# A change to a kernel

A Trainium2 kernel in Tile. Each change is traced through the code before it is run; then its result is given, and at the end why.

## The inputs

From the reference program:

~~~python
D_MODEL = 1024
BATCH = 1
SEQ = 128
DEPTH = 2
DEC_BATCH = 1
DEC_SEQ = 256
PAST_LEN = 128
GRID_W = 64
HEAD_DIM = 64
BRANCH_W = D_MODEL // 2
GLA_HEADS = 4
GLA_DV = BRANCH_W // GLA_HEADS
GLA_DK = GLA_DV // 2
GLA_LOWRANK = 16
GLA_TAU = 16.0
GLA_CHUNK = 32
SWA_Q_HEADS = BRANCH_W // HEAD_DIM
SWA_KV_HEADS = 2
SWA_GROUP = SWA_Q_HEADS // SWA_KV_HEADS
SWA_WINDOW = 128
SWA_BLOCK = 128
NA_HEADS = BRANCH_W // HEAD_DIM
NA_ROWS = 8
NA_COLS = 16
MLP_HIDDEN = 4 * D_MODEL
ROPE_BASE = 10000.0
EPS = 1e-6
Q_BLOCK = 128
SPLIT_SIZES = (
    GLA_HEADS * GLA_DK, GLA_HEADS * GLA_DK, GLA_HEADS * GLA_DV, GLA_HEADS * GLA_DV,
    GLA_LOWRANK, GLA_LOWRANK,
    SWA_Q_HEADS * HEAD_DIM, SWA_KV_HEADS * HEAD_DIM, SWA_KV_HEADS * HEAD_DIM,
    NA_HEADS * HEAD_DIM, NA_HEADS * HEAD_DIM, NA_HEADS * HEAD_DIM,
    D_MODEL, D_MODEL, D_MODEL,
)
IN_W = sum(SPLIT_SIZES)
kernel_name = "hybrid_prefix_diffusion_trunk_step"
~~~

The reference program's inputs, by name, type and shape:

~~~text
x_prompt: float32 [1, 128, 1024]
x_sample: float32 [1, 256, 1024]
state_gla: float32 [1, 2, 2, 4, 64, 128]
cache_swa_k: float32 [1, 2, 128, 2, 64]
cache_swa_v: float32 [1, 2, 128, 2, 64]
cache_na_k: float32 [1, 2, 128, 8, 64]
cache_na_v: float32 [1, 2, 128, 8, 64]
c: float32 [1, 1024]
c_ctx: float32 [1024]
w_mod: float32 [2, 1024, 6144]
b_mod: float32 [2, 6144]
norm1: float32 [2, 1024]
norm2: float32 [2, 1024]
w_in: float32 [2, 1024, 6944]
w_a2_f: float32 [2, 16, 256]
b_a_f: float32 [2, 256]
w_a2_b: float32 [2, 16, 256]
b_a_b: float32 [2, 256]
gla_onorm: float32 [2, 128]
qn_swa: float32 [2, 64]
kn_swa: float32 [2, 64]
sink_swa: float32 [2, 8]
qn_na: float32 [2, 64]
kn_na: float32 [2, 64]
rpb_na: float32 [2, 8, 15, 31]
w_pa: float32 [2, 512, 1024]
w_pb: float32 [2, 512, 1024]
w_pc: float32 [2, 512, 1024]
w_o: float32 [2, 1024, 1024]
w_fc1: float32 [2, 1024, 4096]
w_fc2: float32 [2, 4096, 1024]
~~~

## The kernel

This version passes the check below. Parts that the changes do not touch are left out, as marked.

~~~python
from contextlib import ExitStack
import numpy as np
import concourse.bass as bass
import concourse.tile as tile
from concourse import mybir
from concourse._compat import with_exitstack
F32 = mybir.dt.float32
F32R = mybir.dt.float32r
U8 = mybir.dt.uint8
I32 = mybir.dt.int32
AF = mybir.ActivationFunctionType
ALU = mybir.AluOpType
AX = mybir.AxisListType
D = 1024
KT = 8
T = 384
DEPTH = 2
HID = 4096
EPS = 1e-6
BIG = 1.0e30
LEVELS = (64, 32, 16, 8, 4, 2, 1)
OFF = dict(aq=0, ak=256, av=512, ar=1024, al=1536, bq=1568, bk=2080, bv=2208, cq=2336, ck=2848, cv=3360)
GOFF = dict(a=3872, b=4896, c=5920)
CONDS = ((0, slice(0, 128)), (1, slice(128, 384)))
_PAR = [("c", 16)]
# ... lines 26 to 28 left out
PAR = {}
# ... lines 30 to 33 left out
NPAR = _o
@with_exitstack
def trunk_kernel(ctx: ExitStack, tc: tile.TileContext, A: dict):
    nc = tc.nc
    PSUM = bass.MemoryType.PSUM
    pers = ctx.enter_context(tc.tile_pool(name="pers", bufs=1))
    wpool = ctx.enter_context(tc.tile_pool(name="wpool", bufs=3))
    small = ctx.enter_context(tc.tile_pool(name="small", bufs=4))
    npool = ctx.enter_context(tc.tile_pool(name="npool", bufs=1))
    pmm = ctx.enter_context(tc.tile_pool(name="pmm", bufs=4, space=PSUM))
    pbx = ctx.enter_context(tc.tile_pool(name="pbx", bufs=2, space=PSUM))
    dram = ctx.enter_context(tc.tile_pool(name="dram", bufs=1, space=bass.MemoryType.DRAM))
    def act(out, in_, func=AF.Copy, **kw):
        return nc.scalar.activation(out=out, in_=in_, func=func, **kw)
    def behind(later, earlier):
        tc.add_manual_dep(getattr(later, "ins", later), getattr(earlier, "ins", earlier).name,
                          mybir.DependencyInfo(mybir.DependencyClass.NoSync, mybir.DependencyReason.DATA), reason="issue order")
    def tt(out, a, b, op):
        nc.vector.tensor_tensor(out=out, in0=a, in1=b, op=op)
    def stt(out, a, s, b, op0, op1):
        nc.vector.scalar_tensor_tensor(out=out, in0=a, scalar=s, in1=b, op0=op0, op1=op1)
    def ts(out, a, s1, op0, s2=None, op1=None):
        if op1 is None:
            nc.vector.tensor_scalar(out, a, s1, None, op0=op0)
        else:
            nc.vector.tensor_scalar(out, a, s1, s2, op0=op0, op1=op1)
    def mm(out, lhsT, rhs, start=True, stop=True):
        nc.tensor.matmul(out, lhsT, rhs, start=start, stop=stop)
    def bx2(name):
        return pbx.tile([128, 2, 512], F32, tag="bx", name=name)
    def bank(t, b, shape):
        n = int(np.prod(shape[1:]))
        v = t[0:shape[0], b, 0:n]
        return v if len(shape) == 2 else v.rearrange("p (a b) -> p a b", b=shape[2])
    def bx(shape, name):
        return bank(bx2(name), 0, shape)
    def mid(ap, n):
        p, m = ap.shape
        return ap.rearrange("p (o m) -> p o m", o=1).to_broadcast([p, n, m])
    def last(ap, n):
        p, m = ap.shape
        return ap.rearrange("p (m o) -> p m o", o=1).to_broadcast([p, m, n])
    def load(name, shape, dt=F32):
        t = pers.tile(shape, dt, name=name)
        nc.sync.dma_start(out=t, in_=A[name])
        return t
    par = load("par", [128, NPAR])
    ident = load("ident", [128, 128])
    def P(n):
        return par[:, PAR[n]]
    xt = {}
    def alloc_x(ct):
        return pers.tile([128, T], F32, tag=f"x{ct}", name=f"x{ct}")
    xdram = dram.tile([D, T], F32, name="xdram")
    def load_x(ct, src):
        xt[ct] = alloc_x(ct)
        nc.sync.dma_start(out=xt[ct], in_=src[ct * 128:(ct + 1) * 128, :])
    ones = pers.tile([128, 1], F32, name="ones")
    nc.vector.memset(ones, 1.0)
    sT = pers.tile([128, KT, 32], F32, name="sT")
    nc.gpsimd.memset(sT, 0.0)
    fold = pers.tile([128, 32], F32, name="fold")
    nc.vector.tensor_reduce(out=fold, in_=ident.rearrange("p (b i) -> p i b", i=32), axis=AX.X, op=ALU.add)
    th = small.tile([128, 16], F32, tag="s16", name="th")
    act(th, P("c"), AF.Tanh, scale=0.5)
    stt(th, th, 1.0, P("c"), ALU.add, ALU.mult)
    ts(sT[:, :, 0:2], th.rearrange("p (k c) -> p k c", c=2), 0.5, ALU.mult)
    consts = {}
    def late_consts():
        consts["swam"] = load("swam", [128, 2, T])
        for name, shape in (("lvl", [128, len(LEVELS) * 32]), ("colok", [128, 64])):
            r = wpool.tile([128, 1024], F32, tag="raw", name="mraw", bufs=NRAW)[:, :shape[1]]
            nc.sync.dma_start(out=r, in_=A[name])
            consts[name] = pers.tile(shape, U8, name=name)
            nc.vector.tensor_copy(consts[name], r)
        consts["lvl"] = consts["lvl"].rearrange("p (l t) -> p l t", t=32)
        consts["rope"] = load("rope", [128, 2, 2, 64])
        consts["tb"] = []
        for i in range(2):
            t_ = pers.tile([128, 640], F32, name=f"tb{i}")
            nc.gpsimd.memset(t_, 0.0)
            nc.gpsimd.memset(t_[:, 128:512], -BIG)
            consts["tb"].append(t_)
    def rstd(ss, n, inv):
        xe = small.tile([128, 32], F32, tag="rx", name="rx", bufs=2)[:, :n]
        y = small.tile([128, 32], F32, tag="ry", name="ry", bufs=2)[:, :n]
        t = small.tile([128, 32], F32, tag="rt", name="rt", bufs=2)[:, :n]
        ts(xe, ss, inv, ALU.mult, EPS, ALU.add)
        ts(y.bitcast(I32), xe.bitcast(I32), -0.5, ALU.mult, 1597463007.0, ALU.add)
        for _ in range(3):
            tt(t, y, y, ALU.mult)
            stt(t, t, -0.5, xe, ALU.mult, ALU.mult)
            stt(y, t, 1.5, y, ALU.add, ALU.mult)
        return y
    class Unit:
        alloc = None
        pre = None
        def __init__(self, srcs, comp, split=True, needs=()):
            self.srcs, self.comp, self.split, self.needs = srcs, comp, split, needs
        def load(self):
            if self.alloc:
                self.raw = self.alloc()
            else:
                self.raw = wpool.tile([128, 1024], F32, tag="raw", name="raw", bufs=NRAW)
            for dst, src in self.srcs:
                nc.sync.dma_start(out=dst(self.raw), in_=src)
        def cut(self):
            if not self.split:
                return
            self.hi = wpool.tile([128, 1024], F32R, tag="whi", name="whi", bufs=NHI)
            self.lo = wpool.tile([128, 1024], F32R, tag="wlo", name="wlo", bufs=NHI)
            n = self.n
            act(self.hi[:, :n], self.raw[:, :n])
            tt(self.lo[:, :n], self.raw[:, :n], self.hi[:, :n], ALU.subtract)
    units = []
    def add_unit(srcs, comp, n=1024, split=True, needs=()):
        u = Unit(srcs, comp, split, needs)
        u.n = n
        units.append(u)
    modcol = [pers.tile([128, 48, 2], F32, name=f"modcol{l}") for l in range(DEPTH)]
    a1 = [pers.tile([128, KT, 2], F32, name=f"a1_{l}") for l in range(DEPTH)]
    a2 = [pers.tile([128, KT, 2], F32, name=f"a2_{l}") for l in range(DEPTH)]
    g1 = [pers.tile([128, KT, 2], F32, name=f"g1_{l}") for l in range(DEPTH)]
    mdst = {}
    def mod_cols(l, acc, n, pt, dst, bias):
        for i in range(n):
            nc.tensor.transpose(pt[:, i, :], acc[:, i * 128:(i + 1) * 128], ident)
        v = pt.rearrange("p n (j r) -> p n r j", j=4)[:, :, 0:2, :]
        nc.vector.tensor_reduce(out=dst, in_=v, axis=AX.X, op=ALU.add)
        tt(dst, dst, last(bias, 2), ALU.add)
    def mod_done(l, cc):
        if cc in (3, 9):
            d, n = (a1, f"n1{l}") if cc == 3 else (a2, f"n2{l}")
            stt(d[l], modcol[l][:, 4 * cc - 4:4 * cc + 4, :], 1.0, last(P(n), 2), ALU.add, ALU.mult)
        if cc == 5:
            ts(g1[l], modcol[l][:, 16:24, :], 0.5, ALU.mult)
    class Later:
        needs, pre = (), None
        def __init__(self, comp):
            self.comp = lambda un: comp()
        def load(self):
            pass
        def cut(self):
            pass
    def mod_units(l, cc, alloc, tmp, raw_alloc=None):
        w = A["w_mod"][l].rearrange("(k p) n -> p k n", p=128)
        c4 = slice(4 * cc, 4 * cc + 4)
        out, st = [], {}
        for u in range(4):
            def comp(un, u=u):
                if u == 0:
                    st["acc"] = [alloc(c) for c in range(2)]
                for i in range(2):
                    kt = 2 * u + i
                    wv = un.raw[:, i * 512:(i + 1) * 512]
                    for c in range(2):
                        acc, s_ = st["acc"][c], sT[:, kt, c:c + 1]
                        if kt == 0:
                            ts(acc, wv, s_, ALU.mult)
                        else:
                            stt(acc, wv, s_, acc, ALU.mult, ALU.add)
            src = w[:, 2 * u:2 * u + 2, cc * 512:(cc + 1) * 512]
            un = Unit([(lambda r: r.rearrange("p (k n) -> p k n", k=2), src)], comp, split=False)
            un.n = 1024
            un.alloc = raw_alloc
            out.append(un)
        def total(c):
            if c == 0:
                st["part"] = small.tile([128, 32], F32, tag="part", name="part", bufs=2)
            part = st["part"]
            tr = tmp()
            nc.vector.transpose(tr, st["acc"][c])
            nc.vector.tensor_reduce(out=part[:, 16 * c:16 * c + 16], in_=tr.rearrange("p (b j) -> p b j", j=32), axis=AX.X, op=ALU.add)
            if c == 1:
                pv = part.rearrange("p (c q a) -> p a q c", c=2, a=4)
                ps = bx([128, 4, 2], "md")
                for a in range(4):
                    mm(ps[32 * a:32 * a + 32], fold, pv[:, a])
                tt(modcol[l][:, c4, :], ps, last(P(f"bm{l}")[:, c4], 2), ALU.add)
                mod_done(l, cc)
        for c in range(2):
            out.append(Later(lambda c=c: total(c)))
        return out
    def mod_first(kt, raws, acc_alloc):
        w = A["w_mod"][0].rearrange("(k p) n -> p k n", p=128)
        class U:
            needs, n, pre = (), 0, None
            def load(self):
                self.raw = []
                for s_ in range(2):
                    r = raws(s_)
                    nc.sync.dma_start(out=r, in_=w[:, :, s_ * D + kt * 128:s_ * D + kt * 128 + 128])
                    self.raw.append(r)
            def cut(self):
                pass
            def comp(self, _):
                ps = mdst["first"][:, 0:2, :]
                for s_ in range(2):
                    for k in range(KT):
                        j = k % 4
                        mm(ps[32 * j:32 * j + 32, s_, :], sT[:, k, :], self.raw[s_][:, k, :], k < 4, k >= 4)
                acc = acc_alloc()[:, 0:256]
                act(acc, ps.rearrange("p s n -> p (s n)"))
                pt = mdst["first"][:, 2:4, :]
                m = modcol[0][:, 0:16, :].rearrange("p (s k) c -> p k s c", s=2)[:, kt]
                mod_cols(0, acc, 2, pt, m, P("bm0")[:, 0:16].rearrange("p (s k) -> p k s", s=2)[:, kt])
                stt(a1[0][:, kt, :], m[:, 1, :], 1.0, P("n10")[:, kt:kt + 1].to_broadcast([128, 2]), ALU.add, ALU.mult)
        return U()
    nst = {}
    def norm_acc(ct):
        sq = npool.tile([128, T], F32, tag="nsq", name="nsq", bufs=2)
        act(sq, xt[ct], AF.Square)
        if ct == 0:
            nst["acc"] = npool.tile([128, T], F32, tag="nacc", name="nacc", bufs=1)
            nc.vector.tensor_copy(nst["acc"], sq)
        elif ct < KT - 1:
            tt(nst["acc"], nst["acc"], sq, ALU.add)
        if ct < KT - 2:
            return
        src = nst["acc"] if ct == KT - 2 else sq
        ps = bx([128, 4], "nss")
        for t in range(3):
            mm(ps[:, t:t + 1], src[:, t * 128:(t + 1) * 128], ones)
        if ct == KT - 2:
            nst["ss"] = small.tile([128, 4], F32, tag="nss", name="nsum", bufs=1)
            ts(nst["ss"][:, 0:3], ps[:, 0:3], 1.0 / D, ALU.mult, EPS, ALU.add)
        else:
            nst["ps"] = ps
    hs = {}
    def norm_head():
        n = small.tile([128, 16], F32, tag="nch", name="nch", bufs=1)
        xe, y, xh, t = n[:, 0:3], n[:, 4:7], n[:, 8:11], n[:, 12:15]
        stt(xe, nst["ps"][:, 0:3], 1.0 / D, nst["ss"][:, 0:3], ALU.mult, ALU.add)
        ts(y.bitcast(I32), xe.bitcast(I32), -0.5, ALU.mult, 1597463007.0, ALU.add)
        ts(xh, xe, -0.5, ALU.mult)
        for _ in range(3):
            for c in range(3):
                c1 = slice(c, c + 1)
                stt(t[:, c1], y[:, c1], xh[:, c1], y[:, c1], ALU.mult, ALU.mult)
            stt(y, t, 1.5, y, ALU.add, ALU.mult)
        pr = bx([128, T], "nrs")
        for c in range(3):
            mm(pr[:, c * 128:(c + 1) * 128], y[:, c:c + 1].to_broadcast([128, 128]), ident)
        rs = npool.tile([128, T], F32, tag="nacc", name="nrb", bufs=1)
        act(rs, pr)
        nst["pr"], nst["rs"] = pr, rs
    def new_h():
        hs["hh"] = pers.tile([128, KT, T + 2], F32R, tag="hh", name="hh")
        hs["hl"] = pers.tile([128, KT, T + 2], F32R, tag="hl", name="hl")
    def scaled(ct, sc, sh):
        if ct == 0:
            new_h()
        hh, hl = hs["hh"], hs["hl"]
        for c, s_ in CONDS:
            act(hh[:, ct, s_], xt[ct][:, s_], AF.Copy, scale=sc[:, ct, c:c + 1])
            stt(hl[:, ct, s_], xt[ct][:, s_], sc[:, ct, c:c + 1], hh[:, ct, s_], ALU.mult, ALU.subtract)
        if ct == KT - 1:
            act(hh[:, :, T:], sh)
            tt(hl[:, :, T:], sh, hh[:, :, T:], ALU.subtract)
    def norm_kt(kt, sc, sh, halloc):
        hh, hl = hs["hh"][:, kt, :T], hs["hl"][:, kt, :T]
        u = npool.tile([128, T], F32, tag="nsq", name="nu", bufs=2)
        tt(u, xt[kt], nst["pr"] if kt == 0 else nst["rs"], ALU.mult)
        h = halloc()
        for c, s_ in CONDS:
            act(hh[:, s_], u[:, s_], AF.Identity, scale=sc[:, kt, c:c + 1], bias=sh[:, kt, c:c + 1])
            ts(h[:, s_], u[:, s_], sc[:, kt, c:c + 1], ALU.mult, sh[:, kt, c:c + 1], ALU.add)
        tt(hl, h, hh, ALU.subtract)
    tasks = []
    done = set()
    fronts = set()
    def spawn(name, gen, front=False):
        if front:
            k = 0
            while k < len(tasks) and tasks[k][0] in fronts:
                k += 1
            tasks.insert(k, (name, gen))
            fronts.add(name)
        else:
            tasks.append((name, gen))
    def step(width=None):
        for name, gen in tasks[:width or WIDTH]:
            try:
                next(gen)
            except StopIteration:
                tasks.remove((name, gen))
                done.add(name)
    def drain(names):
        n = 0
        while not all(x in done for x in names):
            step()
            n += 1
            assert n < 100000
# ... lines 327 to 343 left out
    def feat_units(w, c0, nk, xin, evac, first_needs=(), nc_=2, n=T):
# ... lines 345 to 349 left out
        for u in range(nu):
            def comp(un, u=u):
                hh, hl = xin()
                for c in range(nc_):
                    if u == 0:
                        stt_[c] = pmm.tile([128, n], F32, tag="mm", name="mmf")
# ... lines 356 to 371 left out
    def tok_units(l, pieces, evac):
# ... lines 373 to 376 left out
        for u in range(4):
            def comp(un, u=u):
                for t in range(3):
                    if u == 0:
                        stt_[t] = pmm.tile([128, 512], F32, tag="mm", name="mmt")
# ... lines 382 to 402 left out
    def h_in():
        hh, hl = hs["hh"], hs["hl"]
        return (lambda k: hh[:, k, :T]), (lambda k: hl[:, k, :T])
    def z_in():
        hh, hl = hs["hh"], hs["hl"]
        return (lambda k: hh[:, k, :]), (lambda k: hl[:, k, :])
    def x_update(l, ct, ps, gate):
        for c, s in CONDS:
            stt(xt[ct][:, s], ps[:, s], gate[:, ct, c:c + 1], xt[ct][:, s], ALU.mult, ALU.add)
    def mixer(l, mp):
        M = {}
        us = []
        def mt(shape, tag, bufs, name, dt=F32):
            return mp.tile(shape, dt, tag=tag, name=name, bufs=bufs)
        def t2(name, n=512):
            return mt([128, 512], "t2", 4, name)[:, :n]
        def t3(name):
            return mt([128, 770], "t3", 6, name)
        def w25(name):
            return mt([128, 640], "w25", 4, name)
# ... lines 423 to 436 left out
        def new_oT(m):
            M["oTh" + m] = mt([128, 4, T], "oTh", 2, "oTh", F32R)
            M["oTl" + m] = mt([128, 4, T], "oTl", 2, "oTl", F32R)
# ... lines 440 to 469 left out
        def b_norm():
            ss = small.tile([128, 32], F32, tag="ss", name="ss", bufs=2)
# ... lines 472 to 516 left out
        def c_norm(zs, isk):
            ss = small.tile([128, 32], F32, tag="ss", name="ss", bufs=2)
# ... lines 519 to 542 left out
        def attn_prompt(m):
# ... lines 544 to 551 left out
            mx = small.tile([128, 16], F32, tag="mx", name="mx", bufs=2)
            nc.vector.tensor_reduce(out=mx[:, 0:8], in_=s8, axis=AX.X, op=ALU.max)
            sk = P(f"sink{l}")
            if m == "B":
                tt(mx[:, 0:8], mx[:, 0:8], sk, ALU.max)
            ts(mx[:, 8:16], mx[:, 0:8], -1.0, ALU.mult)
            dn = small.tile([128, 16], F32, tag="dn", name="dn", bufs=2)
            prs = [t2("pr").rearrange("p (j k) -> p j k", j=4) for _ in range(2)]
            for i in range(8):
                act(prs[i // 4][:, i % 4, :], s8[:, i, :], AF.Exp, bias=mx[:, 8 + i:9 + i], accum_out=dn[:, i:i + 1])
            if m == "B":
                tt(dn[:, 8:16], sk, mx[:, 0:8], ALU.subtract)
                act(dn[:, 8:16], dn[:, 8:16], AF.Exp)
                tt(dn[:, 0:8], dn[:, 0:8], dn[:, 8:16], ALU.add)
            yield
            nc.vector.reciprocal(dn[:, 0:8], dn[:, 0:8])
            for half, r in halves:
                tt(prs[half], prs[half], last(dn[:, 4 * half:4 * half + 4], 128), ALU.mult)
            yield
            pp = bx2("pp")
# ... lines 572 to 576 left out
            yield
            po = bx([128, 4, 128], "po")
            for j in range(4):
                for half, r in halves:
# ... lines 581 to 585 left out
        def attn_pair(m, j):
            qT = M["qT" + m]
            heads = [j, j + 4] if m == "B" else [2 * j, 2 * j + 1]
            rows = [slice(0, 64), slice(64, 128)]
            if m == "C":
                for tb, h in zip(consts["tb"], heads):
                    stg = t2("stg", 384)
                    rp = A["rpb"]
# ... lines 594 to 597 left out
                                        offset=rp.offset + l * 64 * 3720 + h * 465 + (5 - pr) * 31 + 15,
                                        ap=[[3719, 64], [31, 6], [1, 64]]))
                    nc.vector.copy_predicated(out=tb[:, 128:512].rearrange("p (j c) -> p j c", j=6),
                                              mask=mid(consts["colok"], 6),
                                              data=stg.rearrange("p (j c) -> p j c", j=6))
            scs = [t3("sc").rearrange("p (t k) -> p t k", t=2) for _ in range(2)]
            mxs = [small.tile([128, 4], F32, tag="mx2", name="mx2") for _ in range(2)]
            for t in range(2):
                ps = bx2("ps")
                o = 256 - 128 * t
                for c0, n in ((0, 256), (256, 128)):
                    for i, r in enumerate(rows):
                        kk = M["kTB"][r, 128 + c0:128 + c0 + n] if m == "B" else M["kTC"][r, j, o + c0:o + c0 + n]
                        mm(ps[:, i, c0:c0 + n], qT[r, j, 128 + 128 * t:256 + 128 * t], kk)
                o = 256 - 256 * t
                for i, h in enumerate(heads):
                    bias, floor = ((consts["swam"][:, t, :], P(f"sink{l}")[:, h:h + 1]) if m == "B" else
                                   (consts["tb"][i][:, o:o + T], -3.0e38))
                    nc.vector.tensor_tensor_reduce(out=scs[i][:, t, 0:T], in0=ps[:, i, 0:T], in1=bias, scale=1.0, scalar=floor,
                                                   op0=ALU.add, op1=ALU.max, accum_out=mxs[i][:, t:t + 1])
                if t == 1:
                    done.add(N(f"sc{m}{j}"))
                yield
            for h, sc, mx in zip(heads, scs, mxs):
                dn = small.tile([128, 2], F32, tag="dn2", name="dn2")
                n = T
                if m == "B":
                    n = T + 1
                    nc.vector.tensor_copy(sc[:, :, T:T + 1], P(f"sink{l}")[:, h:h + 1].to_broadcast([128, 2]).rearrange("p (t o) -> p t o", o=1))
                ts(mx[:, 2:4], mx[:, 0:2], -1.0, ALU.mult)
                for t in range(2):
                    act(sc[:, t, 0:n], sc[:, t, 0:n], AF.Exp, bias=mx[:, 2 + t:3 + t], accum_out=dn[:, t:t + 1])
                nc.vector.reciprocal(dn, dn)
                for t in range(2):
                    ts(sc[:, t, 0:T], sc[:, t, 0:T], dn[:, t:t + 1], ALU.mult)
                yield
            pv = []
            for half, (r, h, sc) in enumerate(zip(rows, heads, scs)):
                pT = t3("pT")[:, :768].rearrange("p (c q) -> p c q", c=3)
                pp = bx2("pp")
                for t in range(2):
                    for c in range(3):
                        s = c if (m == "B" or t == 0) else (c + 2) % 3
                        nc.tensor.transpose(pp[:, t, s * 128:(s + 1) * 128], sc[:, t, c * 128:(c + 1) * 128], ident)
                act(pT.rearrange("p c (t q) -> p t c q", t=2), pp[:, :, 0:T].rearrange("p t (c q) -> p t c q", c=3))
                pv.append((r, 64 * half if m == "B" else 64 * h, pT))
                yield
            po = bx([128, 256], "po")
            for c in range(3):
                for r, o, pT in pv:
                    mm(po[r, :], M["v" + m][:, 1 + c, o:o + 64], pT[:, c, :], c == 0, c == 2)
            act(M["oTh" + m][:, j, 128:T], po)
            tt(M["oTl" + m][:, j, 128:T], po, M["oTh" + m][:, j, 128:T], ALU.subtract)
            yield
        def gla_pre():
            ps = bx([128, T], "pal")
            alr = t2("alr", T)
            nc.vector.tensor_copy(alr.rearrange("p (t i r) -> p t i r", t=3, i=4),
                                  M["al"].rearrange("p t (o r) -> p t o r", o=1).to_broadcast([128, 3, 4, 32]))
            for t in range(3):
                nc.tensor.transpose(ps[:, t * 128:(t + 1) * 128], alr[:, t * 128:(t + 1) * 128], ident)
# ... lines 659 to 664 left out
            FP = mt([128, 2, 2, T], "qTB", 1, "FP")
            pz = [bx2("pz") for _ in range(2)]
            for c0, n in ((0, 256), (256, 128)):
                for i in range(4):
                    r = slice(32 * i, 32 * i + 32)
                    mm(pz[i // 2][:, i % 2, c0:c0 + n], wa2[r, :], alT[r, c0:c0 + n])
            e = []
            for d in range(2):
                e.append(t3("e")[:, :768].rearrange("p (a t) -> p a t", a=2))
                for p in range(2):
                    b = P(f"ba{l}")[:, 2 * d + p:2 * d + p + 1]
                    act(e[d][:, p, :], pz[d][:, p, 0:T], AF.Abs, bias=b)
                    ts(FP[:, d, p, :], pz[d][:, p, 0:T], b, ALU.add, 0.0, ALU.min)
                yield
            ex = [act(e[d], e[d], AF.Exp, scale=-1.0) for d in range(2)]
            ln = [act(e[d], e[d], AF.Ln, bias=1.0) for d in range(2)]
            behind(ln[0], ex[1])
            yield
            tot = mt([128, 2], "tot", 1, "tot")
            for d in range(2):
                tt(e[d], FP[:, d], e[d], ALU.subtract)
                for p in range(2):
                    L = e[d][:, p, :]
                    F = FP[:, d, p, :]
# ... lines 689 to 698 left out
        def gla_main():
            qa, ka = M["aqk"][:, 0:2, :], M["aqk"][:, 2:4, :]
            FP = M["FP"]
# ... lines 702 to 709 left out
            As = [As5[:, i] for i in range(3)]
            def products(Q, K, t, put, c0=0, s=None):
                s = t if s is None else s
                pa = bx2("pA")
                ps = [bank(pa, hp, [128, 2, 128]) for hp in range(2)]
                for g in range(2):
                    for hp in range(2):
                        r = slice(64 * hp, 64 * hp + 64)
                        mm(ps[hp][:, g, :], K[r, g, s * 128 - c0:s * 128 - c0 + 128], Q[r, g, t * 128 - c0:t * 128 - c0 + 128])
                for hp in range(2):
                    put(hp, ps[hp])
            Ac = [mt([128, 6, 32], f"Ac{hp}", 1, "Ac") for hp in range(2)]
            def blocks(Q, K, w, x):
                pa = bx2("pA")
                ps = [bank(pa, hp, [128, 6, w]) for hp in range(2)]
                for i in range(6):
                    for hp in range(2):
                        r = slice(64 * hp, 64 * hp + 64)
                        for k in range(128 // w):
                            s0, t0 = (i // 2 * 128 + w * k_ for k_ in (k, k ^ x))
                            mm(ps[hp][w * k:w * k + w, i, :], K[r, i % 2, s0:s0 + w], Q[r, i % 2, t0:t0 + w])
                return ps
            def place(src, w, x, put):
                for hp in range(2):
                    for k in range(128 // w):
                        r, c = slice(w * k, w * k + w), w * (k ^ x)
                        put(As5[r, 0:3, hp, :, c:c + w], src[hp][r].rearrange("p (t g) w -> p t g w", g=2))
# ... lines 737 to 739 left out
            def decay(b):
                E = []
                nb = 768 // (2 * b)
                for d in range(2):
                    v = FP[:, d, :, :].rearrange("p a (n w) -> p (a n) w", w=2 * b)
                    ref = v[:, :, b - 1 + d:b + d].to_broadcast([128, nb, 2 * b])
                    dv = t3("dd")[:, :768].rearrange("p (n w) -> p n w", w=2 * b)
                    tt(dv, v, ref, ALU.subtract)
                    act(dv[:, :, 0:b], dv[:, :, 0:b], AF.Exp, scale=-1.0 / 16)
                    act(dv[:, :, b:], dv[:, :, b:], AF.Exp, scale=1.0 / 16)
                    E.append(dv)
                return E
            E = decay(LEVELS[0])
            yield
            for li, b in enumerate(LEVELS):
                Q, K = t3("Q")[:, :768], t3("K")[:, :768]
# ... lines 756 to 763 left out
                if li + 1 < len(LEVELS):
                    E = decay(LEVELS[li + 1])
# ... lines 766 to 774 left out
            E = []
# ... lines 776 to 783 left out
            Q, K = (t3("Q")[:, :512].rearrange("p (a t) -> p a t", a=2) for _ in range(2))
# ... lines 785 to 796 left out
            QS = []
            for d in range(2):
# ... lines 799 to 801 left out
                else:
                    tb_ = small.tile([128, 2], F32, tag="tots", name="tots")
# ... lines 804 to 809 left out
            KS = t3("ks")[:, :512].rearrange("p (d a t) -> p d a t", d=2, a=2)
            fb = small.tile([128, 2], F32, tag="tots", name="fb")
# ... lines 812 to 837 left out
            for t in range(3):
# ... lines 839 to 850 left out
                ss = small.tile([128, 32], F32, tag="ss", name="ss", bufs=2)
# ... lines 852 to 865 left out
        def after(names, gen):
            while not all(n in done for n in names):
                yield
            yield from gen
        N = lambda s: f"{s}.{l}"
# ... lines 871 to 883 left out
        def ev_cq(t, ps):
            if t == 0:
                drain([N(f"bn{i}") for i in range(3)])
            cqk[t] = w25("cq")[:, :512]
            act(cqk[t], ps)
            if t == 2:
                spawn(N("cq"), c_norm(dict(cqk), False), front=FRONT)
        def ev_ck(t, ps):
            if t == 0:
                drain([N(f"cq{i}") for i in range(3)])
            cqk[t] = w25("ck")[:, :512]
            nc.vector.tensor_copy(cqk[t], ps)
            if t == 2:
                spawn(N("ck"), c_norm(dict(cqk), True), front=FRONT)
        def ev_cv(t, ps):
            act(M["vC"][:, t, :], ps)
            if t == 0:
                nc.gpsimd.dma_start(out=A["o_na_v"][l], in_=M["vC"][:, 0, :])
            if t == 2:
                new_oT("C")
                spawn(N("aCp"), after([N("ck0")], attn_prompt("C")))
                for j in range(4):
                    spawn(N(f"aC{j}"), after([N(f"ck{i}") for i in range(3)] + [N(f"scC{i}") for i in range(j)], attn_pair("C", j)))
                spawn(N("gpre"), after([N("aBp")] + [N(f"aB{j}") for j in range(4)], gla_pre()))
        M["sr"] = {}
        def ev_ar(t, ps):
            s = t2("srt")
            act(s, ps, AF.Tanh, scale=0.5)
            M["sr"][t] = w25("sr")[:, :512]
            stt(M["sr"][t], s, 1.0, ps, ALU.add, ALU.mult)
        def ev_aqk(i, ps):
            if i == 0:
                M["aqk"] = mt([128, 4, T], "aqk", 1, "aqk")
            act(M["aqk"][:, i, :], ps, AF.Copy, scale=0.125 if i < 2 else 1.0)
        if l == 0:
            fps = {}
            for kt in range(KT):
                def comp(un, kt=kt):
                    if kt == 0:
                        for c in range(4):
                            fps[c] = pmm.tile([128, T], F32, tag="mm", name="mmf")
# ... lines 925 to 951 left out
        else:
            def ev_aqk_z(i, ps):
                if i == 0:
                    M["aqk"] = mt([128, 4, T], "aqk", 1, "aqk")
                o = M["aqk"][:, i, :]
                sw = small.tile([128, 2], F32, tag="sw", name="sw")
                nc.vector.tensor_copy(sw, ps[:, T:])
                tt(o, ps[:, :T], nst["rs"], ALU.mult)
                for c, s_ in CONDS:
                    ts(o[:, s_], o[:, s_], sw[:, c:c + 1], ALU.add, 0.125 if i < 2 else 1.0, ALU.mult)
            def ev_bq(t, ps):
                qk[t] = w25("qk")
                (act if t != 1 else nc.vector.tensor_copy)(qk[t][:, 0:512], ps)
# ... lines 965 to 967 left out
                def pre(u=u):
                    for kt in (2 * u, 2 * u + 1):
                        norm_kt(kt, a1[l], modcol[l][:, 0:8, :], lambda: t3("nh")[:, :T])
# ... lines 971 to 976 left out
        def ev_av(t, ps):
            act(M["vA"][:, t, :], ps)
        us += tok_units(l, [(OFF["av"], 512)], ev_av)
        def ev_ar2(t, ps):
            ev_ar(t, ps)
            if t == 2:
                spawn(N("gmain"), after([N("gpre"), N("aCp")] + [N(f"aC{j}") for j in range(4)], gla_main()))
# ... lines 984 to 988 left out
        def o_in(m):
            def f():
                hh, hl = M["oTh" + m.upper()], M["oTl" + m.upper()]
                return (lambda k: hh[:, k, :]), (lambda k: hl[:, k, :])
            return f
        def ev_gate(cp):
            def f(c, ps):
                thr[2 * cp + c] = mt([128, T], "thr", 2, "thr")
                act(thr[2 * cp + c], ps, AF.Tanh, scale=0.5)
            return f
# ... lines 999 to 1026 left out
        def m_in():
            def g(i):
                return lambda k: mh["lo" if k < 4 else "hi"][i][:, k % 4, :]
            return g(0), g(1)
        def ev_o(cp):
            def f(c, ps):
                ct = 2 * cp + c
                x_update(l, ct, ps, g1[l])
                norm_acc(ct)
                scaled(ct, a2[l], modcol[l][:, 24:32, :])
            return f
# ... lines 1038 to 1040 left out
    def mlp(l, fp):
        h2 = {}
        us = []
        def ev1(hp):
            def f(c, ps):
                if not h2:
                    h2["h"] = fp.tile([128, 32, T], F32R, tag="h2h", name="h2h", bufs=1)
                    h2["l"] = fp.tile([128, 32, T], F32R, tag="h2l", name="h2l", bufs=1)
                i = 2 * hp + c
                r = fp.tile([128, T], F32, tag="rl", name="rl", bufs=2)
                sw = small.tile([128, 2], F32, tag="sw", name="sw")
                nc.vector.tensor_copy(sw, ps[:, T:])
                tt(r, ps[:, :T], nst["rs"], ALU.mult)
                for c_, s_ in CONDS:
                    act(r[:, s_], r[:, s_], AF.Relu, bias=sw[:, c_:c_ + 1])
                act(r, r, AF.Square)
                act(h2["h"][:, i, :], r)
                tt(h2["l"][:, i, :], r, h2["h"][:, i, :], ALU.subtract)
            return f
        def h2_in():
            return (lambda k: h2["h"][:, k, :]), (lambda k: h2["l"][:, k, :])
        def ev2(cp):
            def f(c, ps):
                ct = 2 * cp + c
                x_update(l, ct, ps, modcol[l][:, 40:48, :])
                if l == DEPTH - 1:
                    (nc.gpsimd if ct < KT - 2 else nc.scalar).dma_start(out=A["o_y"][ct * 128:(ct + 1) * 128, :], in_=xt[ct])
                else:
                    nc.gpsimd.dma_start(out=xdram[ct * 128:(ct + 1) * 128, :], in_=xt[ct])
                    norm_acc(ct)
                    scaled(ct, a1[l + 1], modcol[l + 1][:, 0:8, :])
            return f
        us += feat_units(A["w_fc1"][l], 0, KT, z_in, ev1(0), nc_=4, n=T + 2)
        us[0].pre = norm_head
        for hp in range(2, 16):
            us += feat_units(A["w_fc1"][l], hp * 256, KT, z_in, ev1(hp), n=T + 2)
        for cp in range(4):
            us += feat_units(A["w_fc2"][l], cp * 256, 32, h2_in, ev2(cp))
        return us
    def weave(us, extra, start, every):
        out = []
        extra = list(extra)
        n = 0
        for i, u in enumerate(us):
            out.append(u)
            while extra and i >= start + n * every:
                out.append(extra.pop(0))
                n += 1
        return out + extra
    import contextlib
    sched = tc.manual_schedule() if MANUAL else contextlib.nullcontext()
    with sched:
        for l in range(DEPTH):
            with tc.tile_pool(name=f"mix{l}", bufs=1) as mp:
                def mods(l_, ccs):
                    def acc(c):
                        return npool.tile([128, 512], F32, tag="nsq", name="macc", bufs=2)
                    def tmp():
                        return mp.tile([128, 512], F32, tag="t2", name="mtr", bufs=4)
                    return [u for cc in ccs for u in mod_units(l_, cc, acc, tmp)]
                us = mixer(l, mp)
                if l == 0:
                    n = [0]
                    def raws(s_):
                        tag, b_, w_ = (("oTh", 2, 1536), ("oTl", 2, 1536), ("kTC", 1, 2560), ("vC", 1, 2048))[(0, 1, 0, 1, 2, 3)[n[0] % 6]]
                        n[0] += 1
                        return mp.tile([128, w_], F32, tag=tag, name="mraw", bufs=b_)[:, :1024].rearrange("p (k n) -> p k n", k=KT)
                    def acc():
                        return mp.tile([128, 512], F32, tag="t2", name="macc", bufs=4)
                    first = us[:KT]
                    us = us[KT:]
                    mod = [mod_first(kt, raws, acc) for kt in range(KT)]
                    for ct in range(KT):
                        load_x(ct, A["x"])
                    mod[0].load()
                    mod[0].load = lambda: None
                    for ct in range(KT):
                        norm_acc(ct)
# ... lines 1119 to 1122 left out
                    def start():
                        norm_head()
                        new_h()
                        pre0()
                        late_consts()
                    first[0].pre = start
                    mdst["pair"] = bx2("md")
                    mdst["first"] = bank(mdst["pair"], 1, [128, 4, 128])
                    run(mix, 0)
                    us = weave(us, mods(0, range(4, MA)), MOD0, MODE0)
                else:
                    norm_head()
                    us = weave(us, mods(1, range(MB, MC)), MOD1, MODE1)
                run(us, RATE)
            with tc.tile_pool(name=f"mlp{l}", bufs=1) as fp:
                us = mlp(l, fp)
                ex = []
                for l_, cc in [(0, i) for i in range(MA, 12)] + [(1, i) for i in (2, 3, 0, 1, 4, 5, 6, 7, 8, 9, 10, 11)[:MB]] if l == 0 else [(1, i) for i in range(MC, 12)]:
                    ex += mod_units(l_, cc, lambda i: fp.tile([128, 512], F32, tag=f"macc{i}", name="macc", bufs=1),
                                    lambda: npool.tile([128, 512], F32, tag="nsq", name="mtr", bufs=2),
                                    lambda: fp.tile([128, 1024], F32, tag="mraw", name="mraw", bufs=2))
                us = weave(us, ex, MODS, MODM)
                run(us, 0)
MANUAL = False
RATE, WIDTH, FRONT = 1.3, 3, False
MF = 1
MA, MB, MC = 10, 6, 10
MOD0, MODE0, MOD1, MODE1, MODS, MODM = 5, 1.5, 12, 2, 2, 1.25
LA = 6, 3
NRAW = 3
NHI = 3
def _consts():
    f = np.float32
    i = np.arange(128)
    swam = np.zeros((128, 2, 384), f)
    swam[:, 0, 128:256] = np.where(i[None, :] <= i[:, None], 0, -BIG)
    swam[:, 1, 0:128] = np.where(i[None, :] >= i[:, None], 0, -BIG)
    lvl = np.zeros((128, len(LEVELS), 32), f)
    j = i[:32]
    for k, b in enumerate(LEVELS):
        lvl[:, k, :] = (i[:, None] % 32 // (2 * b) == j[None, :] // (2 * b)) & (i[:, None] // b % 2 != j[None, :] // b % 2)
    cq = i % 64
    cs = np.clip(cq - 8, 0, 48)
    ck = np.arange(64)
    colok = ((ck[None, :] >= cs[:, None]) & (ck[None, :] < cs[:, None] + 16)).astype(f)
    n = np.arange(256)
    inv = (f(10000.0) ** (-np.arange(16, dtype=f) / f(16))).astype(f)
    ar = (n // 64).astype(f)[:, None] * inv[None, :]
    ac = (n % 64).astype(f)[:, None] * inv[None, :]
    cos = np.concatenate([np.cos(ar), np.cos(ar), np.cos(ac), np.cos(ac)], 1)
    sin = np.concatenate([-np.sin(ar), np.sin(ar), -np.sin(ac), np.sin(ac)], 1)
    rope = np.stack([cos, sin]).reshape(2, 2, 128, 64).transpose(2, 0, 1, 3).astype(f)
    return dict(ident=np.eye(128, dtype=f), swam=swam, lvl=lvl.reshape(128, -1), colok=colok, rope=rope)
def _layout(inputs):
# ... lines 1177 to 1181 left out
    def col(v):
        return v.reshape(-1, 128).T
    par[:, PAR["c"]] = np.stack([col(g["c_ctx"]), col(g["c"][0])], -1).reshape(128, 16)
    wa2 = np.zeros((DEPTH, 32, 512), f)
    for l in range(DEPTH):
        par[:, PAR[f"n1{l}"]] = col(g["norm1"][l])
        par[:, PAR[f"n2{l}"]] = col(g["norm2"][l])
        par[:, PAR[f"ba{l}"]] = np.concatenate([col(g["b_a_f"][l]), col(g["b_a_b"][l])], 1)
        par[:, PAR[f"bm{l}"]] = col(g["b_mod"][l])
        par[:, PAR[f"on{l}"]] = g["gla_onorm"][l][:, None]
        par[:, PAR[f"qc{l}"]] = np.tile(g["qn_na"][l], 2)[:, None]
        par[:, PAR[f"kc{l}"]] = np.tile(g["kn_na"][l], 2)[:, None]
        par[:, PAR[f"sink{l}"]] = g["sink_swa"][l][None, :]
        par[:, PAR[f"qs{l}"]] = g["qn_swa"][l][None, :]
        par[:, PAR[f"ks{l}"]] = g["kn_swa"][l][None, :]
        par[:, PAR[f"kr{l}"]] = g["kn_na"][l][None, :]
        wa2[l, 0:16, 0:256] = g["w_a2_f"][l]
# ... lines 1199 to 1206 left out
_OUTS = dict(o_y=(D, T), o_state=(DEPTH, 2, 4, 64, 128), o_swa_k=(DEPTH, 128, 128), o_swa_v=(DEPTH, 128, 128),
             o_na_k=(DEPTH, 128, 512), o_na_v=(DEPTH, 128, 512))
def _results(r):
    y = r["o_y"].T
    return (np.ascontiguousarray(y[None, :128]), np.ascontiguousarray(y[None, 128:]),
            r["o_state"][None],
            r["o_swa_k"].reshape(1, DEPTH, 128, 2, 64), r["o_swa_v"].reshape(1, DEPTH, 128, 2, 64),
            r["o_na_k"].reshape(1, DEPTH, 128, 8, 64), r["o_na_v"].reshape(1, DEPTH, 128, 8, 64))
def kernel(**inputs):
# ... lines 1216 to 1221 left out
    for k, a in _layout(inputs).items():
        arrays[f"in_{k}_dram"] = a
        aps[k] = nc.dram_tensor(f"in_{k}_dram", a.shape, _mybir.dt.from_np(a.dtype), kind="ExternalInput").ap()
    for k, s in _OUTS.items():
        aps[k] = nc.dram_tensor(f"out_{k}_dram", s, F32, kind="ExternalOutput").ap()
# ... lines 1227 to 1231 left out
~~~

## The check

Each version is built for the chip and then run in the instruction-level simulator with its race detector on. The run must end, and the outputs must be finite and agree with the reference within bounds. A version can fail by a data race, a semaphore race, a deadlock, NaN or inf, wrong values, a read of memory that it has not written, or a refusal by the build. The simulator fills memory that was never written with NaN and refuses most reads of bytes that still belong to an earlier tile. Tile gives a tile its slot at its first write; tiles of one tag take their slots in the order in which the code first writes them, while other ready work may be reordered; a deadlock over slots is found when the kernel is built.

## Change 1, to the kernel above

~~~diff
--- before.py
+++ after.py
@@ -90,14 +90,14 @@
         nc.sync.dma_start(out=xt[ct], in_=src[ct * 128:(ct + 1) * 128, :])
     ones = pers.tile([128, 1], F32, name="ones")
     nc.vector.memset(ones, 1.0)
-    sT = pers.tile([128, KT, 32], F32, name="sT")
+    sT = pers.tile([128, 2 * KT + 30], F32, name="sT")
     nc.gpsimd.memset(sT, 0.0)
     fold = pers.tile([128, 32], F32, name="fold")
     nc.vector.tensor_reduce(out=fold, in_=ident.rearrange("p (b i) -> p i b", i=32), axis=AX.X, op=ALU.add)
     th = small.tile([128, 16], F32, tag="s16", name="th")
     act(th, P("c"), AF.Tanh, scale=0.5)
     stt(th, th, 1.0, P("c"), ALU.add, ALU.mult)
-    ts(sT[:, :, 0:2], th.rearrange("p (k c) -> p k c", c=2), 0.5, ALU.mult)
+    ts(sT[:, 0:16], th, 0.5, ALU.mult)
     consts = {}
     def late_consts():
         consts["swam"] = load("swam", [128, 2, T])
@@ -175,7 +175,7 @@
             pass
         def cut(self):
             pass
-    def mod_units(l, cc, alloc, tmp, raw_alloc=None):
+    def mod_units(l, cc, turn, alloc, tmp, raw_alloc=None):
         w = A["w_mod"][l].rearrange("(k p) n -> p k n", p=128)
         c4 = slice(4 * cc, 4 * cc + 4)
         out, st = [], {}
@@ -187,7 +187,7 @@
                     kt = 2 * u + i
                     wv = un.raw[:, i * 512:(i + 1) * 512]
                     for c in range(2):
-                        acc, s_ = st["acc"][c], sT[:, kt, c:c + 1]
+                        acc, s_ = st["acc"][c], sT[:, 2 * kt + c:2 * kt + c + 1]
                         if kt == 0:
                             ts(acc, wv, s_, ALU.mult)
                         else:
@@ -198,22 +198,34 @@
             un.alloc = raw_alloc
             out.append(un)
         def total(c):
-            if c == 0:
-                st["part"] = small.tile([128, 32], F32, tag="part", name="part", bufs=2)
-            part = st["part"]
+            parts, at = turn
+            if "t" not in parts:
+                parts["t"] = small.tile([128, 192], F32, tag="part", name="part", bufs=1)
             tr = tmp()
             nc.vector.transpose(tr, st["acc"][c])
-            nc.vector.tensor_reduce(out=part[:, 16 * c:16 * c + 16], in_=tr.rearrange("p (b j) -> p b j", j=32), axis=AX.X, op=ALU.add)
-            if c == 1:
-                pv = part.rearrange("p (c q a) -> p a q c", c=2, a=4)
-                ps = bx([128, 4, 2], "md")
-                for a in range(4):
-                    mm(ps[32 * a:32 * a + 32], fold, pv[:, a])
-                tt(modcol[l][:, c4, :], ps, last(P(f"bm{l}")[:, c4], 2), ALU.add)
-                mod_done(l, cc)
+            nc.vector.tensor_reduce(out=parts["t"][:, 32 * at + 16 * c:32 * at + 16 * c + 16],
+                                    in_=tr.rearrange("p (b j) -> p b j", j=32), axis=AX.X, op=ALU.add)
+            parts.setdefault("of", []).append((l, cc))
         for c in range(2):
             out.append(Later(lambda c=c: total(c)))
         return out
+    def mod_fold(parts):
+        of = parts["of"][::2]
+        n = len(of)
+        pv = parts["t"][:, :32 * n].rearrange("p (n c q a) -> p a n q c", c=2, a=4, n=n)
+        ps = bx([128, n * 8], "md")
+        p4 = ps.rearrange("p (n q c) -> p n q c", n=n, c=2)
+        for a in range(4):
+            mm(p4[32 * a:32 * a + 32], fold, pv[:, a])
+        for i, (l, cc) in enumerate(of):
+            c4 = slice(4 * cc, 4 * cc + 4)
+            tt(modcol[l][:, c4, :], p4[:, i], last(P(f"bm{l}")[:, c4], 2), ALU.add)
+            mod_done(l, cc)
+    def mod_group(ccs, alloc, tmp, raw_alloc=None):
+        parts, out = {}, []
+        for i, (l, cc) in enumerate(ccs):
+            out += mod_units(l, cc, (parts, i), alloc, tmp, raw_alloc)
+        return out + [Later(lambda: mod_fold(parts))]
     def mod_first(kt, raws, acc_alloc):
         w = A["w_mod"][0].rearrange("(k p) n -> p k n", p=128)
         class U:
@@ -231,7 +243,7 @@
                 for s_ in range(2):
                     for k in range(KT):
                         j = k % 4
-                        mm(ps[32 * j:32 * j + 32, s_, :], sT[:, k, :], self.raw[s_][:, k, :], k < 4, k >= 4)
+                        mm(ps[32 * j:32 * j + 32, s_, :], sT[:, 2 * k:2 * k + 32], self.raw[s_][:, k, :], k < 4, k >= 4)
                 acc = acc_alloc()[:, 0:256]
                 act(acc, ps.rearrange("p s n -> p (s n)"))
                 pt = mdst["first"][:, 2:4, :]
@@ -241,36 +253,21 @@
         return U()
     nst = {}
     def norm_acc(ct):
+        if ct == 0:
+            nst["acc"] = npool.tile([128, T], F32, tag="nacc", name="nacc", bufs=1)
+            act(nst["acc"], xt[ct], AF.Square)
+            return
         sq = npool.tile([128, T], F32, tag="nsq", name="nsq", bufs=2)
         act(sq, xt[ct], AF.Square)
-        if ct == 0:
-            nst["acc"] = npool.tile([128, T], F32, tag="nacc", name="nacc", bufs=1)
-            nc.vector.tensor_copy(nst["acc"], sq)
-        elif ct < KT - 1:
-            tt(nst["acc"], nst["acc"], sq, ALU.add)
-        if ct < KT - 2:
-            return
-        src = nst["acc"] if ct == KT - 2 else sq
-        ps = bx([128, 4], "nss")
-        for t in range(3):
-            mm(ps[:, t:t + 1], src[:, t * 128:(t + 1) * 128], ones)
-        if ct == KT - 2:
-            nst["ss"] = small.tile([128, 4], F32, tag="nss", name="nsum", bufs=1)
-            ts(nst["ss"][:, 0:3], ps[:, 0:3], 1.0 / D, ALU.mult, EPS, ALU.add)
-        else:
+        tt(nst["acc"], nst["acc"], sq, ALU.add)
+        if ct == KT - 1:
+            ps = bx([128, 4], "nss")
+            for t in range(3):
+                mm(ps[:, t:t + 1], nst["acc"][:, t * 128:(t + 1) * 128], ones)
             nst["ps"] = ps
     hs = {}
     def norm_head():
-        n = small.tile([128, 16], F32, tag="nch", name="nch", bufs=1)
-        xe, y, xh, t = n[:, 0:3], n[:, 4:7], n[:, 8:11], n[:, 12:15]
-        stt(xe, nst["ps"][:, 0:3], 1.0 / D, nst["ss"][:, 0:3], ALU.mult, ALU.add)
-        ts(y.bitcast(I32), xe.bitcast(I32), -0.5, ALU.mult, 1597463007.0, ALU.add)
-        ts(xh, xe, -0.5, ALU.mult)
-        for _ in range(3):
-            for c in range(3):
-                c1 = slice(c, c + 1)
-                stt(t[:, c1], y[:, c1], xh[:, c1], y[:, c1], ALU.mult, ALU.mult)
-            stt(y, t, 1.5, y, ALU.add, ALU.mult)
+        y = rstd(nst["ps"][:, 0:3], 3, 1.0 / D)
         pr = bx([128, T], "nrs")
         for c in range(3):
             mm(pr[:, c * 128:(c + 1) * 128], y[:, c:c + 1].to_broadcast([128, 128]), ident)
@@ -601,7 +598,7 @@
                                               mask=mid(consts["colok"], 6),
                                               data=stg.rearrange("p (j c) -> p j c", j=6))
             scs = [t3("sc").rearrange("p (t k) -> p t k", t=2) for _ in range(2)]
-            mxs = [small.tile([128, 4], F32, tag="mx2", name="mx2") for _ in range(2)]
+            mx = small.tile([128, 8], F32, tag="mx2", name="mx2")
             for t in range(2):
                 ps = bx2("ps")
                 o = 256 - 128 * t
@@ -614,23 +611,30 @@
                     bias, floor = ((consts["swam"][:, t, :], P(f"sink{l}")[:, h:h + 1]) if m == "B" else
                                    (consts["tb"][i][:, o:o + T], -3.0e38))
                     nc.vector.tensor_tensor_reduce(out=scs[i][:, t, 0:T], in0=ps[:, i, 0:T], in1=bias, scale=1.0, scalar=floor,
-                                                   op0=ALU.add, op1=ALU.max, accum_out=mxs[i][:, t:t + 1])
+                                                   op0=ALU.add, op1=ALU.max, accum_out=mx[:, 2 * i + t:2 * i + t + 1])
                 if t == 1:
                     done.add(N(f"sc{m}{j}"))
-                yield
-            for h, sc, mx in zip(heads, scs, mxs):
-                dn = small.tile([128, 2], F32, tag="dn2", name="dn2")
-                n = T
-                if m == "B":
-                    n = T + 1
-                    nc.vector.tensor_copy(sc[:, :, T:T + 1], P(f"sink{l}")[:, h:h + 1].to_broadcast([128, 2]).rearrange("p (t o) -> p t o", o=1))
-                ts(mx[:, 2:4], mx[:, 0:2], -1.0, ALU.mult)
+                    ts(mx[:, 4:8], mx[:, 0:4], -1.0, ALU.mult)
+                yield
+            dn = small.tile([128, 8], F32, tag="dn2", name="dn2")
+            for i, sc in enumerate(scs):
                 for t in range(2):
-                    act(sc[:, t, 0:n], sc[:, t, 0:n], AF.Exp, bias=mx[:, 2 + t:3 + t], accum_out=dn[:, t:t + 1])
-                nc.vector.reciprocal(dn, dn)
+                    act(sc[:, t, 0:T], sc[:, t, 0:T], AF.Exp, bias=mx[:, 4 + 2 * i + t:5 + 2 * i + t], accum_out=dn[:, 2 * i + t:2 * i + t + 1])
+            if m == "B":
+                snk = P(f"sink{l}").rearrange("p (i h o) -> p i h o", i=2, o=1)[:, :, j].to_broadcast([128, 2, 2])
+                tt(dn[:, 4:8].rearrange("p (i t) -> p i t", i=2), mx[:, 4:8].rearrange("p (i t) -> p i t", i=2), snk, ALU.add)
+                act(dn[:, 4:8], dn[:, 4:8], AF.Exp)
+                tt(dn[:, 0:4], dn[:, 0:4], dn[:, 4:8], ALU.add)
+            nc.vector.reciprocal(dn[:, 0:4], dn[:, 0:4])
+            yield
+            for i, sc in enumerate(scs):
                 for t in range(2):
-                    ts(sc[:, t, 0:T], sc[:, t, 0:T], dn[:, t:t + 1], ALU.mult)
-                yield
+                    r_ = dn[:, 2 * i + t:2 * i + t + 1]
+                    if t == 0:
+                        act(sc[:, t, 0:T], sc[:, t, 0:T], AF.Copy, scale=r_)
+                    else:
+                        ts(sc[:, t, 0:T], sc[:, t, 0:T], r_, ALU.mult)
+            yield
             pv = []
             for half, (r, h, sc) in enumerate(zip(rows, heads, scs)):
                 pT = t3("pT")[:, :768].rearrange("p (c q) -> p c q", c=3)
@@ -641,7 +645,7 @@
                         nc.tensor.transpose(pp[:, t, s * 128:(s + 1) * 128], sc[:, t, c * 128:(c + 1) * 128], ident)
                 act(pT.rearrange("p c (t q) -> p t c q", t=2), pp[:, :, 0:T].rearrange("p t (c q) -> p t c q", c=3))
                 pv.append((r, 64 * half if m == "B" else 64 * h, pT))
-                yield
+            yield
             po = bx([128, 256], "po")
             for c in range(3):
                 for r, o, pT in pv:
@@ -1097,7 +1101,7 @@
                         return npool.tile([128, 512], F32, tag="nsq", name="macc", bufs=2)
                     def tmp():
                         return mp.tile([128, 512], F32, tag="t2", name="mtr", bufs=4)
-                    return [u for cc in ccs for u in mod_units(l_, cc, acc, tmp)]
+                    return mod_group([(l_, cc) for cc in ccs], acc, tmp)
                 us = mixer(l, mp)
                 if l == 0:
                     n = [0]
@@ -1137,8 +1141,9 @@
             with tc.tile_pool(name=f"mlp{l}", bufs=1) as fp:
                 us = mlp(l, fp)
                 ex = []
-                for l_, cc in [(0, i) for i in range(MA, 12)] + [(1, i) for i in (2, 3, 0, 1, 4, 5, 6, 7, 8, 9, 10, 11)[:MB]] if l == 0 else [(1, i) for i in range(MC, 12)]:
-                    ex += mod_units(l_, cc, lambda i: fp.tile([128, 512], F32, tag=f"macc{i}", name="macc", bufs=1),
+                for ccs in ([[(0, 10), (0, 11), (1, 2), (1, 3)], [(1, i) for i in (0, 1, 4, 5)]] if l == 0 else
+                            [[(1, i) for i in range(MC, 12)]]):
+                    ex += mod_group(ccs, lambda i: fp.tile([128, 512], F32, tag=f"macc{i}", name="macc", bufs=1),
                                     lambda: npool.tile([128, 512], F32, tag="nsq", name="mtr", bufs=2),
                                     lambda: fp.tile([128, 1024], F32, tag="mraw", name="mraw", bufs=2))
                 us = weave(us, ex, MODS, MODM)
@@ -1147,7 +1152,7 @@
 RATE, WIDTH, FRONT = 1.3, 3, False
 MF = 1
 MA, MB, MC = 10, 6, 10
-MOD0, MODE0, MOD1, MODE1, MODS, MODM = 5, 1.5, 12, 2, 2, 1.25
+MOD0, MODE0, MOD1, MODE1, MODS, MODM = 5, 1.5, 12, 2, 2, 1.15
 LA = 6, 3
 NRAW = 3
 NHI = 3
~~~

### Trace

1. Hunks in order.
- `sT` becomes [128, 46]; the scale writes `sT[:, 0:16]`.
- `mod_units` takes `turn`; pointer scalars read `sT[:, 2*kt+c]`.
- `total` writes a shared "part" tile [128, 192], bufs=1. New `mod_fold` and `mod_group` do one set of four matmuls per group.
- `mod_first` takes lhsT `sT[:, 2k:2k+32]`.
- `norm_acc` squares ct 0 into "nacc" and reduces once, at ct 7. `norm_head` uses `rstd` on PSUM.
- `attn_pair`: one `mx` and one `dn` [128, 8] per pair, the sink term computed apart, one scaling moved to ScalarE, fewer yields.
- Callers use `mod_group`; MODM goes from 1.25 to 1.15.

2. `sT`. The last window is k=7: columns 14 to 45, ending at 46, in bounds. Columns 16 to 45 hold memset zeros and 0 to 15 hold 0.5*th, in order 2k+c, so column 2k+c equals the old `sT[:, k, c]`. Question: do the rows that used to be zero now matter? For k=0, row 2 of the quadrant gets the k=1 vector times the k=0 weights, which is finite but meaningless. `mod_cols` transposes and keeps `[:, :, 0:2, :]` of `"p n (j r) -> p n r j"`, with r running to 32, so only rows 0 and 1 of each quadrant are summed. The rest lands in columns that this slice drops, and stays finite. Closed.

3. Part tile. The widest group is `range(4, 10)`: 6 × 32 = 192 columns, exactly the tile. The others have 4, 4, 4 and 2 members. For `at=5, c=1` the write is 176 to 191. `of` receives each (l, cc) twice, and `[::2]` keeps one of each. The fold reads `:32*n`, all written by the 2n totals, which precede it in the list. Bufs=1: a later group's first total comes after the earlier group's fold in program order, so its slot waits only on earlier matmuls.

4. Fold indices. The flat index within n is 16c + 4q + a, matching `(n c q a)`. The rhs `pv[:, a]` is [128, n, 4, 2] with steps 32, 4, 16: three free dims after the partition. The output `p4[32a:32a+32]` is contiguous, n*8 ≤ 48 fp32 columns, inside one bank. Is that operand legal? The Trainium skill (SBUF) describes an operand as one start address with step/count pairs in a 4-D layout, and partitions come from dim 0, as here. Three free dims fit that, though a builder limit specific to matmul is not printed. Each a writes its own 32-partition quadrant, so its `start=True` clears only that quadrant's bits (PSUM page), and all n blocks are written by that one matmul. The tensor_tensor reads `p4[:, i]` as [128, 4, 2] against a bias of the same shape, with one PSUM input.

5. Lateness: does a reader of `modcol` now come before its fold in program order? Such a read would meet unwritten bytes. Layer 0 mixer: 6 × 6 + 1 = 37 extras, start 5, every 1.5. The fold is n=36, threshold 59, so it follows unit 59; the old last total was n=35, 57.5, after unit 58. The first reader of `g1[0]`, `a2[0]` is `ev_o`. Several unit lists are left out, so a lower bound comes from the 1024-column raw tile. After the first eight units (four [128, T] accumulators, the size of aqk, and the 512 bq columns), the other B columns need at least 4 units, C 12, av 4, ar 4, gates 24, the three 512-row projections 12: at least 60 before the output matrix, and its first pair of column blocks ends at unit 61 or later. 59 < 61. That bound rests on widths in `OFF`/`GOFF` and the raw tile, with the exact list unseen.

6. Layer 1 mixer: 4 × 6 + 1 = 25 extras, start 12, every 2; fold n=24, after unit 60. aqk and bq add 8 units, so `ev_o` starts at about 69. `g1[1]` comes from ccs 4 and 5, folded in the layer 0 MLP. Closed.

7. Layer 0 MLP: fc1 has 4 + 14 × 2 = 32 units, fc2 has 4 × 8 = 32. Group one's fold is n=24: 2 + 27.6 = 29.6, after unit 30. `ev2(0)` first runs at unit 39 and needs `modcol[0][:, 40:48]` (ccs 10, 11) and `a1[1]` (ccs 2, 3), all in group one. Group two's fold is n=49: 58.35, after unit 59. `modcol[1][:, 0:8]` is read by `scaled` only at `ct == KT - 1`, unit 63. Within each fold, cc 2 precedes 3, 4 precedes 5, 8 precedes 9, as `mod_done` needs. Layer 1 MLP: 13 extras, the fold after unit 16, long before `ev2`. The numbers close it.

8. Norm. ct 0 writes `nacc`; ct 1 to 7 add `sq`; at ct 7 the three matmuls read the full sum. `nacc` has bufs=1 and alternates with `rs`: `rs` was last read in fc1 or the mixer's early units, before ct 0. `act(rs, pr)` needs the accumulator released, whose last readers are the `nss` matmuls, upstream of `pr` itself. No cycle. `rstd` computes sum/1024 + EPS and the same three iterations; its first `tensor_scalar` has one PSUM input and writes SBUF. One `nss` tile stays held in `pbx`, leaving the other slot for "nrs". `nst["ss"]` has no printed reader left.

9. Attention maximum. `mx[:, 2i+t]` is filled in t=0 and t=1; the negation under `if t == 1` reads all four after both. Exp for i=1, t=1 uses column 7. In B, the floor still puts the sink inside the maximum.

10. Sink. `(i h o)` with i=2, o=1 gives h=4; `[:, :, j]` leaves [128, 2, 1], heads j and j+4, as `heads` says. dn 4:8 = sink − max, exponentiated and added to dn 0:4: the same denominator as the old extra column. In C, dn 4:8 is neither written nor read. The in-place `Copy` with a pointer scale is an ordinary ACTIVATE operand.

11. Slots. Does joining the two pT halves overfill t3 (6)? Three pairs in flight hold 6 score tiles. Pair 0 then transposes its sc 0 (last read), after which pT 0 is first written, then the same for half 1: each pT replaces a score tile already read. Two per pair at every point, so 6. The `bx2` tiles are consumed inside the segment. `mx2` and `dn2` hold three of four. What hidden tasks hold beside the pairs is left out, but the per-pair demand does not rise.

12. Space: part grows by 512 bytes; `sT` shrinks by 840 and two small tags vanish.

13. Forecast: nothing found fails. The riskiest access is `ev_o`'s read of `a2[0]` after the delayed fold; weave's threshold 59 against at least 61 closes it. The residue is the unseen unit list and the three-dim matmul operand. A pass is expected.

Verdict before the run: it passes the check (chance of passing: 86 in 100).

### Result

The version passed the check. It also gave the right result on a Trainium2 chip.

## Why change 1 passed

A near version read memory that it had not written, or went out of bounds:

~~~text
RuntimeError: Attempt to read data for sbuf tensor modcol1_91 (id: 13) accessed memory that's uninitialized
~~~

From that version to this one:

~~~diff
--- before.py
+++ after.py
@@ -1153,5 +1153,5 @@
 MF = 1
 MA, MB, MC = 10, 6, 10
-MOD0, MODE0, MOD1, MODE1, MODS, MODM = 5, 1.5, 12, 2, 2, 1.25
+MOD0, MODE0, MOD1, MODE1, MODS, MODM = 5, 1.5, 12, 2, 2, 1.15
 LA = 6, 3
 NRAW = 3
~~~

The place most easily broken is the delayed fold. `mod_fold` writes `modcol` for a whole group at once, after the group's last `total`, while `scaled` reads `modcol[l + 1][:, 0:8, :]` at `ct == KT - 1`.

In the layer 0 MLP the two groups give 2 × (4 × 6 + 1) = 50 extras, so the second fold, which holds ccs 0 and 1 of layer 1, is n = 49. From the printed loops and the 1024-column raw tile, fc1 has 32 units and fc2 has 32, so the last unit is 63.

`weave` adds an extra once `i >= start + n * every`. With MODM 1.15 that is 2 + 56.35 = 58.35: the fold follows unit 59, four units before the read. With 1.25 it is 63.25, which no unit reaches, so `return out + extra` puts the fold after unit 63. The read then comes first in program order, and Tile can only order a read after writes already traced.

The near version differs in MODM alone, and its message names `modcol1`, uninitialized. The message does not name the reader; this read in `scaled` is the likely one. The rule, that a read must follow its write in the traced order, comes from the code's order and the message. The old code wrote `modcol` per column block, so 1.25 was harmless there.

The trace in hindsight. The forecast was right. Step 7 decided it: its count, n = 49, "58.35, after unit 59", against the read at unit 63 recounts correctly. No other first reader of ccs 0 and 1 is printed before it.

Step 13 calls `ev_o`'s read of `a2[0]` "The riskiest access"; the near run broke on `modcol1` instead, whose fold needs the smaller MODM.

Step 8's "leaving the other slot for "nrs"" is not shown in layer 0, where `mdst["pair"]` also takes a `pbx` tile and the order is left out; "nrs" can reuse the "nss" slot once `rstd` has read it.

Step 5's bound of 60 rests on left-out unit lists. The pass settles that bound's consequence, the three-dim matmul operand of step 4, and the slots of step 11.

To carry over. When work that wrote its results piece by piece is batched into one late write and placed by a schedule such as `weave`, compute the position of that last item and compare it with the first reader's unit, including the case where the threshold passes the end of the list.
